# A change to a kernel

A Trainium2 kernel in Tile. Each change is traced through the code before it is run; then its result is given, and at the end why.

## The inputs

From the reference program:

~~~python
D_MODEL = 1024
BATCH = 1
SEQ = 1024
DEPTH = 1
GRID_W = 64
CTX_LEN = 256
N_HEADS_M = 4
D_MLSTM = 1024
HEAD_DIM_M = D_MLSTM // N_HEADS_M
MLSTM_CHUNK = 128
CONV_W = 3
N_GROUPS_S = 4
D_SGU = 1024
GROUP_DIM_S = D_SGU // N_GROUPS_S
SGU_CHUNK = 128
D_FF = 2816
N_MOD = 9
POS_BASE = 10000.0
F_BIAS_LO = 3.0
F_BIAS_HI = 6.0
EPS = 1e-6
PROJ_SIZES = (D_MLSTM, D_MLSTM, D_MLSTM, 4 * N_HEADS_M, D_MLSTM, D_SGU, D_SGU, D_MODEL, D_MODEL)
N_STATE_PIECES = 4
D_PROJ = sum(PROJ_SIZES)
kernel_name = 'hybrid_mlstm_sgu_macaron_block'
_drawn_inputs = setup_inputs
def setup_inputs(seed: int = 0) -> dict:
    key = jax.random.key(seed)
    ks = jax.random.split(key, 28)
    f32 = jnp.float32
    L = DEPTH
    def nrm(k, shape, s):
        return jax.random.normal(k, shape, f32) * s
    def gain(k, shape):
        return 1.0 + 0.05 * jax.random.normal(k, shape, f32)
    i_bias = nrm(ks[10], (L, 2, N_HEADS_M), 0.1)
    f_bias = jnp.linspace(F_BIAS_LO, F_BIAS_HI, N_HEADS_M, dtype=f32) + nrm(ks[11], (L, 2, N_HEADS_M), 0.1)
    return {
        'x': nrm(ks[0], (BATCH, SEQ, D_MODEL), 1.0),
        'c': nrm(ks[1], (BATCH, D_MODEL), 1.0),
        'ctx': nrm(ks[2], (BATCH, CTX_LEN, D_MODEL), 1.0),
        'c_ctx': nrm(ks[3], (D_MODEL,), 1.0),
        'w_ada': nrm(ks[4], (L, D_MODEL, N_MOD * D_MODEL), 0.5 * D_MODEL ** -0.5),
        'b_ada': nrm(ks[5], (L, N_MOD * D_MODEL), 0.01),
        'g_ffn1': gain(ks[6], (L, D_MODEL)),
        'w_ffn1_in': nrm(ks[7], (L, D_MODEL, 2 * D_FF), D_MODEL ** -0.5),
        'w_ffn1_out': nrm(ks[8], (L, D_FF, D_MODEL), D_FF ** -0.5),
        'g_mix': gain(ks[9], (L, D_MODEL)),
        'w_in': nrm(ks[12], (L, D_MODEL, D_PROJ), D_MODEL ** -0.5),
        'b_gates': jnp.stack([i_bias, f_bias], axis=2).reshape(L, 4 * N_HEADS_M),
        'conv_qk_w': nrm(ks[13], (L, CONV_W, 2 * D_MLSTM), CONV_W ** -0.5),
        'conv_qk_b': nrm(ks[14], (L, 2 * D_MLSTM), 0.01),
        'g_head': gain(ks[15], (L, D_MLSTM)),
        'g_sgu': gain(ks[16], (L, D_SGU)),
        'w_s': nrm(ks[17], (L, N_GROUPS_S, SGU_CHUNK, SGU_CHUNK), SGU_CHUNK ** -0.5),
        'b_s': 1.0 + nrm(ks[18], (L, N_GROUPS_S, SGU_CHUNK), 0.1),
        'w_branch_a': nrm(ks[19], (L, D_MLSTM, D_MODEL), D_MLSTM ** -0.5),
        'w_branch_b': nrm(ks[20], (L, D_SGU, D_MODEL), D_SGU ** -0.5),
        'w_out': nrm(ks[21], (L, D_MODEL, D_MODEL), D_MODEL ** -0.5),
        'g_ffn2': gain(ks[22], (L, D_MODEL)),
        'w_ffn2_in': nrm(ks[23], (L, D_MODEL, 2 * D_FF), D_MODEL ** -0.5),
        'w_ffn2_out': nrm(ks[24], (L, D_FF, D_MODEL), D_FF ** -0.5),
        'g_final': gain(ks[25], (D_MODEL,)),
    }
def setup_inputs(seed=0):
    import zlib
    import numpy as np
    out = dict(_drawn_inputs(seed))
    spreads = {}
    factors = {'ctx': 8.0,
     'c_ctx': 6.7,
     'b_ada': 7.727,
     'g_ffn1': 8.0,
     'g_mix': 5.962,
     'conv_qk_w': 63.08,
     'conv_qk_b': 64.0,
     'g_head': 64.0,
     'g_sgu': 8.0,
     'b_s': 6.049,
     'g_ffn2': 8.0}
    for name, (base, spread) in spreads.items():
        noise = np.random.default_rng([zlib.crc32(name.encode()), seed]).standard_normal(out[name].shape)
        drawn = base * np.exp(spread * noise) if base else spread * noise
        out[name] = __import__('jax').numpy.asarray(drawn.astype(out[name].dtype))
    for name, factor in factors.items():
        out[name] = (out[name] * factor).astype(out[name].dtype)
    return out
~~~

## The kernel

This version passes the check below. Parts that the changes do not touch are left out, as marked.

~~~python
from collections import deque
from contextlib import ExitStack
import numpy as np
import concourse.bass as bass
import concourse.tile as tile
from concourse import mybir
F32 = mybir.dt.float32
F32R = mybir.dt.float32r
I32 = mybir.dt.int32
AF = mybir.ActivationFunctionType
ALU = mybir.AluOpType
PSUM = bass.MemoryType.PSUM
DRAM = bass.MemoryType.DRAM
D = 1024
SEQ = 1024
CTX = 256
DFF = 2816
NH = 4
HD = 256
NKT = D // 128
NF = DFF // 128
EPS = 1e-6
BIG = 1e30
BLK1 = [3, 3, 3, 3, 3, 2, 2, 3]
OUT_DT = {3: 2, 2: 4}
NFP = NF // 2
VEC = {}
# ... lines 28 to 34 left out
NVEC = _o
COST = lambda f: getattr(f, 'cost', 512)
P0 = 2
MODG = lambda d: d % 2 == 0
def _weight_order():
    def ffn(w_in, w_out, blks, passes):
        f0 = pg = 0
        for bi, nf in enumerate(blks):
            for _ in range(passes if bi == 0 else 1):
                for f in range(2 * f0, 2 * (f0 + nf)):
                    yield w_in, f, 1024
            np_ = NKT // OUT_DT[nf]
            for _ in range(3 if bi == len(blks) - 1 else 1):
                for p in range(np_):
                    yield w_out, pg + p, OUT_DT[nf] * nf * 128
            pg += np_
            f0 += nf
    def panel(name, i, w=1024):
        for j in range(2):
            yield name, (i, j), w
# ... lines 55 to 71 left out
def build(tc, a, out):
    nc = tc.nc
    ctx = ExitStack()
    with ctx:
        _build(ctx, tc, nc, a, out)
def _build(ctx, tc, nc, a, out):
    V, S, G, T = nc.vector, nc.scalar, nc.gpsimd, nc.tensor
    def pool(name, **kw):
        return ctx.enter_context(tc.tile_pool(name=name, bufs=1, reuse_waits="tile", **kw))
# ... lines 81 to 86 left out
    wp = cw.enter_context(tc.tile_pool(name="w", bufs=1, reuse_waits="tile"))
    hsp = dr.tile([2, NKT, 128, 512], F32, name="hsp")
    ybsp = dr.tile([2, NKT, 128, 512], F32, name="ybsp")
    yasp = dr.tile([2, NKT, 128, 512], F32, name="yasp")
    osp = dr.tile([2, NKT, 128, 512], F32, name="osp")
    gsp = [dr.tile([2, NKT, 128, 512], F32, name=f"gsp{i}") for i in range(2)]
    scr = dr.tile([2, 64, 2, 128], F32, name="scr")
    vec = cp.tile([128, NVEC], F32, name="vec")
    nc.sync.dma_start(vec, a["vec"])
    cst = cp.tile([128, 5, 128], F32, name="cst")
# ... lines 97 to 99 left out
    ones = cp.tile([128, 128], F32, name="ones")
    G.memset(ones, 1.0)
    epst = cp.tile([128, 1], F32, name="epst")
    G.memset(epst, EPS)
    def vc(name, i):
        o = VEC[name][0] + i
        return vec[:, o:o + 1]
    def vs_(name):
        o, w = VEC[name]
        return vec[:, o:o + w]
    def t2(name, dt=F32, shape=(128, 512)):
        return tp.tile(list(shape), dt, name=name, tag="t2", bufs=12)
    def mm_ps(name):
        return ps.tile([128, 512], F32, name=name, tag="mm", bufs=4)
    def sm_ps(name):
        return ps.tile([128, 512], F32, name=name, tag="sm", bufs=4)
    def conv(src, w, tag="hl"):
        raw = wp.tile([128, w], F32, name="raw", tag="raw", bufs=2)
        nc.sync.dma_start(raw, src)
        hl = wp.tile([128, 2, w], F32R, name="hl", tag="hl", bufs=3)
        S.copy(hl[:, 0, :], raw)
        V.tensor_sub(hl[:, 1, :], raw, hl[:, 0, :].bitcast(F32))
        return hl
    class Weights:
        def __init__(self):
            self.order = deque(_weight_order())
            self.ready = deque()
            self.held = 0
        def load(self):
            n, i, w = self.order.popleft()
            src = a[n][i][:, :w] if n != "wv" else (a["wv0"][i[1]] if i[0] == 0 else a["wv"][i[0] - 1, i[1]])
            self.ready.append((n, i, conv(src, w)))
            self.held += 1
        def take(self, n, i):
            if not self.ready:
                self.load()
            n_, i_, hl = self.ready.popleft()
            assert (n, i) == (n_, i_)
            return hl
        def done(self, n=1):
            self.held -= n
            while self.order and self.held < 3:
                self.load()
    W = Weights()
    def split(hl, src):
        S.copy(hl[:, 0, :], src)
        V.tensor_sub(hl[:, 1, :], src, hl[:, 0, :].bitcast(F32))
    todo = deque()
    def nop():
        pass
    credit = [0]
    def pump(w):
        credit[0] = min(credit[0] + w, 512) if todo else 0
        while todo and credit[0] >= 512:
            f = todo.popleft()
            credit[0] -= COST(f)
            f()
    def flush():
        while todo:
            todo.popleft()()
    def mm3(pt, terms):
        n = len(terms) * 3
        i = 0
        for lh, ll, rh, rl in terms:
            for x, y in ((lh, rh), (lh, rl), (ll, rh)):
                T.matmul(pt, x, y, start=i == 0, stop=i == n - 1)
                i += 1
            pump(rh.shape[-1])
    def wk(hl, k, w=128, o=0):
        return hl[:, 0, o + k * w:o + (k + 1) * w], hl[:, 1, o + k * w:o + (k + 1) * w]
    NT = (512, 512, 256)
    def proj(pt, wl, hn, tb, sl=slice(None)):
        mm3(pt, [wk(wl, k) + (hn[tb][k][:, 0, sl], hn[tb][k][:, 1, sl]) for k in range(NKT)])
    def hnpage(tb, name):
        if tb == 2:
            return t2(name, F32R, (128, 2, 256))
        return hnp.tile([128, 2, 512], F32R, name=name, tag=f"pg{tb}", bufs=8)
    class Norm:
        act = False
        def __init__(self, h, nt, eng, alt=1):
            self.h, self.nt, self.eng, self.alt = h, nt, eng, alt
        def sq(self, d, first=None):
            nt = self.nt
            if d == 0 if first is None else first:
                self.acc = t2("acc")
                S.activation(self.acc[:, :nt], self.h[d], AF.Square)
            else:
                sq = t2("sq")
                S.activation(sq[:, :nt], self.h[d], AF.Square)
                (self.eng if d % self.alt == 0 else V).tensor_tensor(self.acc[:, :nt], self.acc[:, :nt], sq[:, :nt], ALU.add)
        def rstd(self):
            nj = self.nt // 128
            p4 = sm_ps("p4")
            for j in range(nj):
                T.matmul(p4[:, j:j + 1], self.acc[:, j * 128:(j + 1) * 128], ones[:, 0:1], start=True, stop=True)
            y = rsqrt(p4[:, :nj], nj, 1.0 / D, self.act)
            self.diag = t2("diag")
            for j in range(nj):
                V.tensor_scalar(self.diag[:, j * 128:(j + 1) * 128], ident, y[:, j:j + 1], None, ALU.mult)
        def bcast(self):
            rb = sm_ps("rb")
            T.matmul(rb[:, :self.nt], ones, self.diag[:, :self.nt], start=True, stop=True)
            self.rb = rb[:, :self.nt]
        def stat(self):
            for d in range(NKT):
                self.sq(d)
            self.rstd()
            self.bcast()
        def mod(self, d, sc, sh, hi, lo):
            t = t2("nt")[:, :self.nt]
            V.scalar_tensor_tensor(t, self.h[d], sc[:, d:d + 1], self.rb, ALU.mult, ALU.mult)
            if MODG(d):
                S.activation(t, t, AF.Identity, bias=sh[:, d:d + 1])
                S.copy(hi, t)
                G.tensor_tensor(lo, t, hi.bitcast(F32), ALU.subtract)
            else:
                S.activation(hi, t, AF.Identity, bias=sh[:, d:d + 1])
                V.scalar_tensor_tensor(lo, t, sh[:, d:d + 1], hi.bitcast(F32), ALU.add, ALU.subtract)
        def queue(self, sc, sh, pages, off=0, gap=(6, 4)):
            todo.extend([nop] * gap[0] + [self.rstd] + [nop] * gap[1] + [self.bcast])
            for d in range(NKT):
                def f(d=d):
                    pg = pages[d]
                    self.mod(d, sc, sh, pg[:, 0, off:off + self.nt], pg[:, 1, off:off + self.nt])
                todo.append(f)
        def inplace(self, d, sc, sh):
            t = self.h[d]
            V.scalar_tensor_tensor(t, t, sc[:, d:d + 1], self.rb, ALU.mult, ALU.mult)
            S.activation(t, t, AF.Identity, bias=sh[:, d:d + 1])
    class Factors:
        def __init__(self, lo, hi):
            self.lo, self.hi = lo, hi
            self.pages = {}
        def put(self, alloc, p, src):
            pg = alloc(p)
            split(pg, src)
            self.pages.setdefault(p, []).append(pg)
        def ready(self, p):
            return len(self.pages.get(p, ())) == 4
        def early(self, alloc, p, k):
            self.put(alloc, p, self.lo[k if p == 1 else k + 4])
        def late(self, alloc, half):
            x1, x2, y1, y2 = self.lo[:4], self.lo[4:], self.hi[:4], self.hi[4:]
            def sub(eng, dst, a_, b_):
                return lambda: eng.tensor_tensor(dst, a_, b_, ALU.subtract)
            def put(p, src):
                return lambda: self.put(alloc, p, src)
            res = []
            for k in range(4):
                res += half(k) + [sub(V, x1[k], y1[k], x1[k]), put(5, x1[k])]
            for k in range(4):
                res += half(k + 4) + [sub(V, x1[k], y2[k], x1[k]), put(6, x1[k]), sub(G, y1[k], y2[k], y1[k])]
            for k in range(4):
                res += [put(7, y1[k]), sub(G, x2[k], x2[k], x1[k])]
            res += [put(4, x2[k]) for k in range(4)]
            res += [put(3, y2[k]) for k in range(4)]
            return res
    SEQ = (1, 5, 6, 7, 2, 4, 3)
    HSEQ = (1, 2, 5, 6, 7, 4, 3)
    class Gate:
        def __init__(self, name, raw, ring, depth, sums, pairs, head):
            self.name, self.raw, self.ring, self.depth, self.sums, self.pairs = name, raw, ring, depth, sums, pairs
            fs = [f for kp in range(pairs) for f in (kp, kp + pairs)]
            self.head = fs[:head]
            self.steps = [(f, p) for p in HSEQ for f in self.head] + [(f, p) for f in fs[head:] for p in SEQ]
            self.order = deque(self.steps)
            self.ready = deque()
            self.held = 0
            self.s = {}
            self.u = {}
            self.g = {}
        def fill(self):
            while self.order and self.held < self.depth:
                self.load()
        def half(self, f, i):
            s = self.s.setdefault(f, {})
            if i not in s:
                s[i] = self.raw(f)
                nc.sync.dma_start(s[i], a[self.name][2 * f + i])
            return s[i][:, 0:512], s[i][:, 512:1024]
        def load(self):
            f, p = key = self.order.popleft()
            if p in (1, 2):
                src = self.half(f, 0)[p - 1]
                self.half(f, 1)
            else:
                a1, a2 = self.half(f, 0)
                b1, b2 = self.half(f, 1)
                s = self.s[f]
                if p == 5:
                    s["s1"] = self.sums("s1")
                    G.tensor_tensor(s["s1"], b1, b2, ALU.add)
                elif p == 6:
                    G.tensor_tensor(b1, a1, b1, ALU.subtract)
                    G.tensor_tensor(a1, s["s1"], a1, ALU.subtract)
                elif p == 3:
                    G.tensor_tensor(a2, a2, a1, ALU.subtract)
                src = {6: a1, 5: s["s1"], 7: b1, 4: b2, 3: a2}[p]
            hl = self.ring()
            split(hl, src)
            self.ready.append((key, hl))
            self.held += 1
            if p == 3:
                del self.s[f]
        def prod(self, pt, f, p, pages, first):
# ... lines 305 to 307 left out
            for k in range(4):
                sl = slice(k * 128, (k + 1) * 128)
                for x, y in ((0, 0), (0, 1), (1, 0)):
                    T.matmul(pt, hl[:, x, sl], pages[p][k][:, y, :], start=first and i == 0, stop=i == 11,
                             skip_group_check=not first)
                    i += 1
                pump(512)
            self.held -= 1
            self.fill()
        def step(self, f, p, pages, store):
            u = self.u.setdefault(f, {})
            bank = {1: "A", 2: "A", 6: "B", 7: "B", 4: "B", 5: "C", 3: "C"}[p]
            first = p in (1, 6, 5)
            if first:
                u[bank] = mm_ps("qa") if bank == "A" or bank == "B" and f in self.head else sm_ps("qb")
            pt = u[bank]
            self.prod(pt, f, p, pages, first)
            if p == 1:
                u["p1"] = t2("p1")
                S.copy(u["p1"], pt)
            elif p == 6:
                u["u1"] = t2("u1")
                V.tensor_add(u["u1"], u["p1"], pt)
            elif p == 7:
                u["y2"] = t2("y2")
                V.tensor_add(u["y2"], u["p1"], pt)
                V.tensor_add(u["y2"], u["y2"], u["C"])
            elif p == 2:
                u["x1"] = t2("x1")
                S.activation(u["x1"], pt, AF.Silu)
            elif p == 4:
                V.tensor_add(u["p1"], u["p1"], pt)
                V.tensor_mul(u["x1"], u["x1"], u["p1"])
            elif p == 3:
                x2 = u["u1"]
                V.tensor_add(x2, x2, pt)
                S.activation(x2, x2, AF.Silu)
                V.tensor_mul(x2, x2, u["y2"])
                self.out(f, u["x1"], x2, store)
                del self.u[f]
        def out(self, f, lo, hi, store):
            kp = f % self.pairs
            if f < self.pairs:
                self.g[kp] = lo, hi
                store(1, kp, lo)
                return
            lo1, hi1 = self.g.pop(kp)
            store(2, kp, lo)
            store(3, kp, hi)
            t1, t_2, t3, t4 = (t2("ft") for _ in range(4))
            V.tensor_sub(t1, hi1, lo1)
            store(5, kp, t1)
            V.tensor_sub(t_2, hi, t1)
            store(6, kp, t_2)
            G.tensor_tensor(t3, hi, hi1, ALU.subtract)
            store(7, kp, t3)
            G.tensor_tensor(t4, lo, t_2, ALU.subtract)
            store(4, kp, t4)
    OSEQ = (1, 2, 4, 7, 6, 5, 3)
    class Out:
        def __init__(self, name, raw, fsp, hlsp, graw, wring, gring, depth):
            self.name, self.raw, self.fsp, self.hlsp = name, raw, fsp, hlsp
            self.graw, self.wring, self.gring, self.depth = graw, wring, gring, depth
            self.order = deque((p, kp) for p in OSEQ for kp in range(NFP))
            self.rw = {}
            self.ready = deque()
        def fill(self):
            while self.order and len(self.ready) < self.depth:
                self.load()
        def page(self, f):
            if f not in self.rw:
                self.rw[f] = self.raw(f)
                nc.sync.dma_start(self.rw[f], a[self.name][f])
            return self.rw[f][:, 0:512], self.rw[f][:, 512:1024]
        def load(self):
            p, kp = self.order.popleft()
            if p in self.hlsp:
                g = self.gring()
                nc.sync.dma_start(g.bitcast(F32), self.hlsp[p][kp])
            else:
                g = self.graw()
                nc.sync.dma_start(g, self.fsp[p][kp])
            if p in (1, 2):
                src = self.page(kp if p == 1 else kp + NFP)[0]
            else:
                a11, a21 = self.page(kp)
                a12, a22 = self.page(kp + NFP)
                if p == 7:
                    V.tensor_tensor(a21, a11, a21, ALU.subtract)
                elif p == 6:
                    G.tensor_tensor(a11, a22, a11, ALU.subtract)
                elif p == 5:
                    G.tensor_tensor(a12, a12, a11, ALU.subtract)
                src = {4: a22, 7: a21, 6: a11, 5: a22, 3: a12}[p]
            w = self.wring()
            split(w, src)
            if p == 4:
                V.tensor_tensor(a22, a22, a21, ALU.add)
            if p not in self.hlsp:
                gr, g = g, self.gring()
                split(g, gr)
            self.ready.append((p, kp, w, g))
        def run(self, post):
            for p in OSEQ:
                grp = p not in (2, 3)
                if grp:
                    pts = [(sm_ps if p in (4, 6) else mm_ps)("po") for _ in range(4)]
                for kp in range(NFP):
                    p_, kp_, w, g = self.ready.popleft()
                    assert (p, kp) == (p_, kp_)
                    for m, pt in enumerate(pts):
                        sl = slice(m * 128, (m + 1) * 128)
                        for i, (x, y) in enumerate(((0, 0), (0, 1), (1, 0))):
                            T.matmul(pt, w[:, x, sl], g[:, y, :], start=grp and kp == 0 and i == 0,
                                     stop=kp == NFP - 1 and i == 2, skip_group_check=not grp)
                        pump(512)
                    self.fill()
                post(p, pts)
    def rsqrt(src, n, scale, act=False):
        x = cp.tile([128, 8], F32, name="rs_x", tag="rs_x", bufs=2)[:, :n]
        y = cp.tile([128, 8], F32, name="rs_y", tag="rs_y", bufs=2)[:, :n]
        z = cp.tile([128, 8], F32, name="rs_z", tag="rs_z", bufs=2)[:, :n]
# ... lines 430 to 440 left out
    sc2 = cp.tile([128, 2, 8], F32, name="sc2")
    S.activation(sc2[:, 0, :], vs_("c"), AF.Silu)
    S.activation(sc2[:, 1, :], vs_("c_ctx"), AF.Silu)
    mods = cp.tile([128, 9, 2, 8], F32, name="mods")
    cp.tile([128, 32], F32, name="pad")
    def ada_load(page, m, hf, k):
        pgt = page()
        o = m * 1024 + hf * 512
        nc.sync.dma_start(pgt, a["w_ada"][k, :, o:o + 512])
        return pgt
    def ada_acc(eng, acc, pgt, q, k, first):
        if eng is G:
            G.tensor_scalar(acc if first else pgt, pgt, sc2[:, q, k:k + 1], 0.0, ALU.mult, ALU.add)
            if not first:
                G.tensor_tensor(acc, acc, pgt, ALU.add)
        elif first:
            eng.tensor_scalar(acc, pgt, sc2[:, q, k:k + 1], 0.0, ALU.mult, ALU.add)
        else:
            eng.scalar_tensor_tensor(acc, pgt, sc2[:, q, k:k + 1], acc, ALU.mult, ALU.add)
    def ada_red(acc, red, hf):
        tr = t2("adtr")
        V.transpose(tr, acc)
        V.tensor_reduce(red[:, hf * 16:(hf + 1) * 16], tr.rearrange("p (b r) -> p b r", r=32),
                        mybir.AxisListType.X, ALU.add)
    def ada_fin(red, m, q):
        p8 = sm_ps("p8")
        T.matmul(p8[:, 0:32], grp4, red, start=True, stop=True)
        for r in range(4):
            sl = slice(32 * r, 32 * r + 32)
            V.tensor_add(mods[sl, m, q, :], p8[sl, 0:32].rearrange("p (d r) -> p d r", r=4)[:, :, r],
                         vs_("b_ada")[sl, m * 8:(m + 1) * 8])
    def ada_steps(page, accp, m, conds):
        reds = [cp.tile([128, 32], F32, name="adred", tag="adred", bufs=4) for _ in conds]
        for hf in range(2):
            accs = [accp.tile([128, 512], F32, name="adacc", tag=f"adacc{i}", bufs=1) for i in range(2)]
# ... lines 476 to 492 left out
    NQ = 4
    QW = 1024 // NQ
    QD = QW // 128
    KP = 512 // QW
    def ada_pages(qt):
        pages = []
        for kp in range(NKT // KP):
            pg = hnp.tile([128, KP, 2, QW], F32, name="adapg", tag=f"pg{1 - qt // 2}", bufs=8)
            for i in range(KP):
                src = a["w_ada"][kp * KP + i].rearrange("p (m c) -> p m c", m=9)[:, 0:2, qt * QW:(qt + 1) * QW]
                nc.sync.dma_start(pg[:, i], src)
            pages.append(pg)
        return pages
    def ada_mm(pages):
        pr = sm_ps("adr")
        for k in range(NKT):
            T.matmul(pr[0:2, 0:2 * QW], sc2[:, :, k], pages[k // KP][:, k % KP].rearrange("p m c -> p (m c)"),
                     start=k == 0, stop=k == NKT - 1)
        return pr
    def ada_out(qt, pr):
        row = t2("adrow", shape=(2, 2 * QW))
        S.copy(row, pr[0:2, 0:2 * QW])
        pc = sm_ps("adc")
        for i in range(2 * QD):
            T.matmul(pc[:, 2 * i:2 * i + 2], row[:, i * 128:(i + 1) * 128], ident[0:2, 0:2], start=True, stop=True)
        sl = slice(qt * QD, (qt + 1) * QD)
        bv = vs_("b_ada").rearrange("p (m d) -> p m d", m=9)
        for q in range(2):
            V.tensor_add(mods[:, 0:2, q, sl],
                         pc[:, 0:4 * QD].rearrange("p (m d q) -> p m d q", m=2, q=2)[:, :, :, q], bv[:, 0:2, sl])
            scale_mod(0, 1, q, "g_ffn1", sl)
    smod = cp.tile([128, 3, 2, 8], F32, name="smod")
    def scale_mod(i, m, q, g, sl=slice(0, 8)):
        V.scalar_tensor_tensor(smod[:, i, q, sl], mods[:, m, q, sl], 1.0, vs_(g)[:, sl], ALU.add, ALU.mult)
    hgate = cp.tile([128, 2, 2, 8], F32, name="hgate")
    def half_gate(i, m, q):
        V.tensor_scalar(hgate[:, i, q, :], mods[:, m, q, :], 0.5, None, ALU.mult)
    def ffn(hn, tbs, w_in, w_out, blks, h, gate, gpage, pieces, sq, after, hook=None, early=None):
# ... lines 531 to 567 left out
            def outp(dt, piece, hl, o):
                tb, off, nt = piece
                po = mm_ps("po")[:, :nt]
                sl = slice(off, off + nt)
                mm3(po, [wk(hl, f, 128, o) + (gp[f, tb][:, 0, sl], gp[f, tb][:, 1, sl]) for f in range(nf)])
                hv = h[tb][dt][:, sl]
                V.scalar_tensor_tensor(hv, po, gate(tb)[:, dt:dt + 1], hv, ALU.mult, ALU.add)
# ... lines 575 to 592 left out
    with ExitStack() as c1:
        fq = c1.enter_context(tc.tile_pool(name="ffn1q", bufs=1, reuse_waits="tile"))
        fp = c1.enter_context(tc.tile_pool(name="ffn1", bufs=1, reuse_waits="tile"))
        h = [[fp.tile([128, 512], F32, name="h", tag="h", bufs=16) for _ in range(NKT)] for _ in range(2)]
        h.append([fp.tile([128, 256], F32, name="hc", tag="hc", bufs=8) for _ in range(NKT)])
        def load_x(tb, ds_):
            for d in ds_:
                nc.sync.dma_start(h[tb][d], a["cT"][d] if tb == 2 else a["xT"][d, :, tb * 512:(tb + 1) * 512])
        def add_pos(tb, d):
            if tb == 2:
                return
            hv = h[tb][d].rearrange("p (r c) -> p r c", c=64)
            if d < 4:
                pv = pos[:, d * 16 + tb * 8:d * 16 + tb * 8 + 8].unsqueeze(2).to_broadcast([128, 8, 64])
            else:
                o = 64 + (d - 4) * 64
                pv = pos[:, o:o + 64].unsqueeze(1).to_broadcast([128, 8, 64])
            (G if d % 3 == 1 else V).tensor_tensor(hv, hv, pv, ALU.add)
        def gpage1(tb):
            if tb == 2:
                return fq.tile([128, 2, 256], F32R, name="gc", tag="gc", bufs=3)
            return fq.tile([128, 2, 512], F32R, name="g", tag="g", bufs=6)
        def adapg1():
            return fq.tile([128, 512], F32, name="adapg", tag="adapg", bufs=2)
        hn = [[hnpage(tb, "hn") for _ in range(NKT)] for tb in range(3)]
        pos = fq.tile([128, 320], F32, name="pos")
# ... lines 619 to 630 left out
        def mod0(n, tb, d):
            q = 1 if tb == 2 else 0
            n.mod(d, smod[:, 0, q, :], mods[:, 0, q, :], hn[tb][d][:, 0, :], hn[tb][d][:, 1, :])
        def sq0(n, tb, d):
            add_pos(tb, d)
            n.sq(d)
# ... lines 637 to 652 left out
        def it(f, *args):
            return lambda: f(*args)
        def step():
            next(bg)
        def slow(fs, every, off=0):
            for i, f in enumerate(fs):
                todo.append(f)
                if i % every == off:
                    todo.append(step)
        def early(nx, skip, every):
            fs = [nop] * skip + [it(sq0, ns[nx], nx, d) for d in range(8)] + [nop] * 4 + [ns[nx].rstd] + [nop] * 4
            fs += [ns[nx].bcast] + [it(mod0, ns[nx], nx, d) for d in range(8)]
            slow(fs, every)
        def early0():
            early(1, 6, 6)
        def early1():
            early(2, 0, 6)
        def early2():
            slow([nop] * 20, 3)
# ... lines 672 to 688 left out
        def hook(bi):
            if bi > 0:
                while not gate_done:
                    next(bg)
                if bi < len(BLK1) - 1:
                    slow([nop] * 16, 8, 7)
                else:
                    step()
                    step()
        hn2 = [None] * 3
        nj = {}
        def sq1(piece, dt):
            tb = piece[0]
            if dt == 0:
                nj[tb] = Norm(h[tb], NT[tb], G, 2)
            nj[tb].sq(dt)
            if tb < 2:
                nc.sync.dma_start(hsp[tb, dt], h[tb][dt])
        def after1(piece):
            tb = piece[0]
            q = 1 if tb == 2 else 0
            hn2[tb] = [hnpage(tb, "hn") for _ in range(NKT)]
            nj[tb].queue(smod[:, 1, q, :], mods[:, 3, q, :], hn2[tb])
# ... lines 712 to 714 left out
    with ExitStack() as c2:
        ma = c2.enter_context(tc.tile_pool(name="mixa", bufs=1, reuse_waits="tile"))
        mp = c2.enter_context(tc.tile_pool(name="mix", bufs=1, reuse_waits="tile"))
        bgB = ma.tile([128, 16], F32, name="bgB")
        nc.sync.dma_start(bgB, a["b_gates"].partition_broadcast(128))
        GN = ma.tile([128, 10, 16], F32, name="GN")
        Cst = [[mp.tile([128, 2, 257], F32, name="Cst", tag="C", bufs=8) for _ in range(NH)] for _ in range(2)]
        def v1pages(tag):
            pgs = [mp.tile([128, 4, 257], F32, name="v1", tag=tag, bufs=2) for _ in range(2)]
            for p_ in pgs:
                G.memset(p_[:, :, 256:257], 1.0)
            return pgs
        def vpanel(h_):
            w = 272 if h_ == 0 else 256
            return [W.take("wv", (h_, i)) for i in range(2)], w
        def vproj(pan, w, tb, i):
            pv = mm_ps("pv")
            terms = []
            for k in range(NKT):
                hl = pan[k // 4]
                pgs = hn[tb][k]
                sl = slice(i * 128, (i + 1) * 128)
                terms.append((pgs[:, 0, sl], pgs[:, 1, sl]) + wk(hl, k % 4, w))
            mm3(pv[:, :w], terms)
            return pv
        def gcols(pv, i):
            V.tensor_add(GN[:, i, :], pv[:, 256:272], bgB)
        def conv3(dst, pre, ct, n):
            o = VEC["conv_w"][0]
            w = [vec[:, o + j * 16 + ct:o + j * 16 + ct + 1] for j in range(3)]
            V.tensor_scalar(dst, pre[:, 1:1 + n], w[1], vc("conv_b", ct), ALU.mult, ALU.add)
            V.scalar_tensor_tensor(dst, pre[:, 0:n], w[0], dst, ALU.mult, ALU.add)
            V.scalar_tensor_tensor(dst, pre[:, 2:2 + n], w[2], dst, ALU.mult, ALU.add)
        def kq_pre(w, tbs, n):
            pre = mp.tile([128, 1026], F32, name="pre", tag="pre", bufs=1)[:, :n + 2]
            G.memset(pre[:, 0:1], 0.0)
            G.memset(pre[:, n + 1:n + 2], 0.0)
            o = 1
            for tb in tbs:
                pk = mm_ps("pk")
                proj(pk[:, :NT[tb]], w, hn, tb)
                S.copy(pre[:, o:o + NT[tb]], pk[:, :NT[tb]])
                o += NT[tb]
            return pre
        v1c = []
        ktc = [ma.tile([128, 4, 256], F32, name="ktc", tag="hm", bufs=2) for _ in range(2)]
        vpc = [ma.tile([128, 4, 257], F32, name="vpc", tag="qT", bufs=2) for _ in range(2)]
        for p_ in vpc:
            G.memset(p_[:, :, 256:257], 1.0)
        prec = [ma.tile([128, 4, 258], F32, name="prec", tag="kT", bufs=2) for _ in range(2)]
# ... lines 765 to 775 left out
        def kconv(ct):
            kT = t2("kTc")[:, :256]
            conv3(kT, prec[ct // 4][:, ct % 4, :], 8 + ct, 256)
            S.activation(kT, kT, AF.Silu)
            return kT
        def ktr(ct, kT):
            pts = [sm_ps("ptc")[:, 0:128] for _ in range(2)]
            for i in range(2):
                T.transpose(pts[i], kT[:, i * 128:(i + 1) * 128], ident)
            for i in range(2):
                V.tensor_copy(ktc[i][:, ct // 2, (ct % 2) * 128:(ct % 2 + 1) * 128], pts[i])
# ... lines 787 to 804 left out
        v1 = [ma.tile([128, 4, 257], F32, name="v1", tag="v1h", bufs=2) for _ in range(2)]
# ... lines 806 to 831 left out
        R = t2("R", shape=(128, 2, 128))
        V.tensor_copy(R, rp[:, 0:256].rearrange("p (a b) -> p a b", a=2))
        Q = mp.tile([128, 5, 128], F32, name="Q", tag="pre", bufs=1)
# ... lines 835 to 843 left out
        GR = t2("GR", shape=(1, 256))
# ... lines 845 to 849 left out
            def sel(x):
                return x[:, 0:40].rearrange("p (i h) -> p h i", h=4)[:, h_, :]
# ... lines 852 to 872 left out
        mc = gm.tile([128, 2], F32, name="mc")
        V.tensor_copy(mc, pc[:, 0:2])
        decB = gm.tile([128, 128], F32, name="decB")
# ... lines 876 to 881 left out
        COL = gm.tile([128, 3, 128], F32, name="COL")
# ... lines 883 to 888 left out
        CB = t2("CB", shape=(128, 320))
# ... lines 890 to 900 left out
        RB = t2("RB", shape=(64, 2, 128))
# ... lines 902 to 904 left out
        def row(d, i, h_):
            return 64 * d + 4 * i + h_
        def wvt(d, i, h_, vsl):
            wv = mp.tile([128, 257], F32, name="wv", tag="wv", bufs=4)
            r = row(d, i, h_)
            G.tensor_scalar(wv, vsl, COL[:, 2, r:r + 1], None, ALU.mult)
            return wv
        def state(d, i, h_, ksl, vsl, first):
            wv = wvt(d, i, h_, vsl)
            r = row(d, i, h_)
            for kt in range(2):
                pu = sm_ps("pu")
                T.matmul(pu[:, 0:257], ksl[:, kt * 128:(kt + 1) * 128], wv, start=True, stop=True)
                C = Cst[d][h_][:, kt, :]
                if first:
                    S.copy(C, pu[:, 0:257])
                else:
                    V.scalar_tensor_tensor(C, C, decB[:, r:r + 1], pu[:, 0:257], ALU.mult, ALU.add)
# ... lines 923 to 928 left out
        def kq(wname, ct, cidx):
            w = W.take(wname, ct)
            pre = kq_pre(w, [0, 1], 1024)
            W.done()
            tag = "kT" if wname == "wk" else "qT"
            kT = ma.tile([128, 1024], F32, name=tag, tag=tag, bufs=2)
            conv3(kT, pre, cidx, 1024)
            S.activation(kT, kT, AF.Silu)
            return kT
        for h_ in range(NH):
            if h_ > 0:
                v1 = [ma.tile([128, 4, 257], F32, name="v1", tag="v1h", bufs=2) for _ in range(2)]
# ... lines 941 to 948 left out
            ktok = [mp.tile([128, 4, 256], F32, name="ktok", tag="ktok", bufs=2) for _ in range(2)]
# ... lines 950 to 958 left out
            P = {}
# ... lines 960 to 969 left out
                    def rows(q):
                        return scr[d].rearrange("(i h) q t -> h i q t", h=4)[h_, 2 + 4 * hf:6 + 4 * hf, q, :].partition_broadcast(128)
# ... lines 972 to 985 left out
            hm = [ma.tile([128, 4, 256], F32, name="hm", tag="hm", bufs=2) for _ in range(2)]
            mv = mp.tile([128, 8, 2], F32, name="mv", tag="mv", bufs=2)
            done = set()
            for t in range(8):
                for d in range(2):
# ... lines 991 to 994 left out
                    qi = mp.tile([128, 2, 128], F32, name="qi", tag="qi", bufs=4)
# ... lines 996 to 1003 left out
                    dn = mp.tile([128, 1], F32, name="dn", tag="dn", bufs=4)
# ... lines 1005 to 1011 left out
                    else:
                        V.scalar_tensor_tensor(hmv, pn[:, 0:256], dn, hmv, ALU.mult, ALU.add)
                        st = mp.tile([128, 6], F32, name="st", tag="st", bufs=2)
# ... lines 1015 to 1019 left out
            for hf in range(2):
                for nn in range(4):
                    n = hf * 4 + nn
                    V.tensor_scalar(hm[hf][:, nn, :], hm[hf][:, nn, :], mv[:, n, 0:1], rs[:, n:n + 1], ALU.subtract, ALU.mult)
            for c_ in range(2):
                ct = 2 * h_ + c_
# ... lines 1026 to 1049 left out
    with ExitStack() as c3:
        sp_ = c3.enter_context(tc.tile_pool(name="sgu", bufs=1, reuse_waits="tile"))
        def mpage(name, dt=F32, shape=(128, 1024)):
            return sp_.tile(list(shape), dt, name=name, tag="m", bufs=10)
        wsT = sp_.tile([128, 4, 128], F32, name="wsT")
        nc.sync.dma_start(wsT, a["wsT"].rearrange("p (g t) -> p g t", g=4))
        bsB = sp_.tile([128, 4, 128], F32, name="bsB")
        nc.sync.dma_start(bsB, a["b_s"].rearrange("a (g t) -> a g t", g=4).partition_broadcast(128))
        vn = [mpage("vn") for _ in range(8)]
        stv = sp_.tile([128, 8, 4, 6], F32, name="stv")
# ... lines 1060 to 1067 left out
        mvv = sp_.tile([128, 8, 2], F32, name="mvv")
        for i in range(8):
            V.bn_aggr(mvv[:, i, :], stv[:, i])
        ms = sp_.tile([128, 8], F32, name="ms")
# ... lines 1072 to 1096 left out
        def load_split(src):
            pages = [[None] * NKT for _ in range(2)]
            for tb in range(2):
                for k in range(NKT):
                    r_ = t2("ld")
                    nc.sync.dma_start(r_, src[tb, k])
                    pages[tb][k] = hnpage(tb, "yp")
                    split(pages[tb][k], r_)
            return pages
        def branch(y, wname, gi, fin):
            for dt in range(NKT):
                w = W.take(wname, dt)
                for tb in range(2):
                    gt = t2("gt")
                    nc.sync.dma_start(gt, gsp[gi][tb, dt])
                    S.activation(gt, gt, AF.Sigmoid)
                    pp = mm_ps("ppb")
                    proj(pp, w, y, tb)
                    if tb == 1:
                        W.done()
                    fin(dt, tb, gt, pp)
        yb = load_split(ybsp)
        m = [mpage("m") for _ in range(NKT)]
        def fin_b(dt, tb, gt, pp):
            V.tensor_mul(m[dt][:, tb * 512:(tb + 1) * 512], gt, pp)
        branch(yb, "w_b", 1, fin_b)
        ya = load_split(yasp)
        def fin_a(dt, tb, gt, pp):
            V.tensor_mul(gt, gt, pp)
            mv_ = m[dt][:, tb * 512:(tb + 1) * 512]
            V.tensor_add(mv_, mv_, gt)
        branch(ya, "w_a", 0, fin_a)
        mixp = [[None] * NKT for _ in range(2)]
        for tb in range(2):
# ... lines 1131 to 1133 left out
    fx = ctx.enter_context(tc.tile_pool(name="fx", bufs=1, side="right", reuse_waits="tile"))
    ch = ExitStack()
    h2p = ch.enter_context(tc.tile_pool(name="h2", bufs=1, side="right", reuse_waits="tile"))
    h2 = [[h2p.tile([128, 512], F32, name="h2", tag="h2", bufs=16) for _ in range(NKT)] for _ in range(2)]
    for tb in range(2):
        for d in range(NKT):
            nc.sync.dma_start(h2[tb][d], hsp[tb, d])
    def fxpage(name, dt=F32R, shape=(128, 2, 512)):
        return fx.tile(list(shape), dt, name=name, tag="fx", bufs=12)
    def fpage(p):
        if p in (1, 2):
            return hnpage(0, "fa")
        return hnpage(1, "fb") if p in (5, 6) else fxpage("fc")
    F = Factors(h2[0], h2[1])
    m7, m6 = smod[:, 2, 0, :], mods[:, 6, 0, :]
    s1s = [fx.tile([128, 2, 512], F32, name="s1s", tag="fx", bufs=12) for _ in range(2)]
    s1v = deque(pg[:, i, :] for pg in s1s for i in range(2))
    HEAD = 3
    q = Gate("w2i", lambda f: fxpage("rawh", F32, (128, 1024)), None, 4, lambda n: s1v.popleft(), NFP, HEAD)
    for i in (1, 0):
        for f in q.head:
            q.half(f, i)
    with cw:
        n3 = [Norm(h2[tb], 512, V) for tb in range(2)]
        for tb in range(2):
            for dt in range(NKT):
                w = W.take("w_o", dt)
                pp = mm_ps("pwo")
                proj(pp, w, mixp, tb)
                W.done()
                hv = h2[tb][dt]
                V.scalar_tensor_tensor(hv, pp, mods[:, 5, 0, dt:dt + 1], hv, ALU.mult, ALU.add)
                n3[tb].sq(dt)
                nc.sync.dma_start(hsp[tb, dt], hv)
            if tb == 0:
                todo.extend([nop] * 4 + [n3[0].rstd] + [nop] * 4 + [n3[0].bcast])
                for p in (1, 2):
                    for k in range(4):
                        todo.append(lambda k=k, p=p: n3[0].inplace(k if p == 1 else k + 4, m7, m6))
                        todo.append(lambda k=k, p=p: F.early(fpage, p, k))
        flush()
    with ExitStack() as c4:
        xp = c4.enter_context(tc.tile_pool(name="x", bufs=1, reuse_waits="tile"))
        def xpage(tag, name, shape=(128, 1024), dt=F32):
            return xp.tile(list(shape), dt, name=name, tag=tag, bufs=4)
        ringn = [0, None]
        def ring():
            i = ringn[0]
            ringn[0] += 1
            if ringn[1] is None or i % 9 < 4:
                return xpage("ring", "ring", (128, 2, 512), F32R)
            return ringn[1].tile([128, 2, 512], F32R, name="ring", tag="ring2", bufs=5)
        HLP = (3, 5, 6)
        fsp = {p: dr.tile([NFP, 128, 512], F32, name=f"fsp{p}") for p in SEQ if p not in HLP}
        hlsp = {p: dr.tile([NFP, 128, 2, 512], F32, name=f"fsp{p}") for p in HLP}
        def store(p, kp, t):
            if p in HLP:
                pg = rg.tile([128, 2, 512], F32R, name="fhl", tag="sums_h", bufs=2)
                split(pg, t)
                nc.sync.dma_start(hlsp[p][kp], pg.bitcast(F32))
            else:
                nc.sync.dma_start(fsp[p][kp], t)
        q.ring = ring
        q.raw = lambda f: xpage("raw", "rawq")
        q.fill()
        n1_ = n3[1]
        todo.extend([n1_.rstd] + [nop] * 3 + [n1_.bcast])
        todo.extend(F.late(fpage, lambda k: [lambda: n1_.inplace(k, m7, m6)]))
        for f, p in q.steps:
            while not F.ready(p):
                todo.popleft()()
            if p == 3 and ringn[1] is None:
                ch.close()
                rg = c4.enter_context(tc.tile_pool(name="rg", bufs=1, side="right", reuse_waits="tile"))
                ringn[:] = [0, rg]
                q.depth = 9
                q.sums = lambda n: rg.tile([128, 512], F32, name=n, tag="sums", bufs=2)
            q.step(f, p, F.pages, store)
        h3 = []
        def hpage(d):
            if d < 2:
                return rg.tile([128, 1024], F32, name="h3", tag="sums_h", bufs=2)
            return fxpage("h3", F32, (128, 1024))
        def rawpage(f):
            if f < 4 or 12 <= f < 16:
                return hnp.tile([128, 1024], F32, name="rw", tag="pg0", bufs=8)
            if f < 12:
                return hnp.tile([128, 1024], F32, name="rw", tag="pg1", bufs=8)
            return fxpage("rw", F32, (128, 1024))
        o = Out("w2o", rawpage, fsp, hlsp, lambda: xpage("raw", "graw", (128, 512)),
                lambda: xpage("ring", "wring", (128, 2, 512), F32R),
                lambda: rg.tile([128, 2, 512], F32R, name="gring", tag="ring2", bufs=5), 4)
        o.fill()
# ... lines 1227 to 1231 left out
        warm = cp.tile([128, 1], F32, name="warm")
# ... lines 1233 to 1237 left out
        X, Y = [None] * 4, [None] * 4
        def acc(tb, d, src):
            V.scalar_tensor_tensor(hv[tb][d], src, gate[:, d:d + 1], hv[tb][d], ALU.mult, ALU.add)
        def put(tb, d, pool_):
            n_ = nj[tb]
            o_ = t2("fo")
            if pool_:
                S.activation(o_, n_.h[d], AF.Copy, scale=vc("g_final", d))
                G.tensor_tensor(o_, o_, n_.rs, ALU.mult)
            else:
                V.scalar_tensor_tensor(o_, n_.h[d], vc("g_final", d), n_.rb, ALU.mult, ALU.mult)
            nc.sync.dma_start(out[d, :, tb * 512:(tb + 1) * 512], o_)
        def copy_rb(n_):
            n_.rs = t2("rbs")
            S.copy(n_.rs, n_.rb)
        def later(fs, cost):
            for f in fs:
                f.cost = cost
                todo.append(f)
        def post(p, pts):
            ms = list(enumerate(pts))
            if p == 1:
                for m, pt in ms:
                    X[m] = t2("px")
                    S.copy(X[m], pt)
            elif p == 2:
                later([lambda m=m, pt=pt: acc(0, m, pt) for m, pt in ms], 2048)
            elif p == 4:
                later([lambda m=m, pt=pt: acc(0, m + 4, pt) for m, pt in ms], 2048)
            elif p == 7:
                for m, pt in ms:
                    Y[m] = t2("py")
                    S.copy(Y[m], pt)
            elif p == 6:
                S.activation(warm, epst, AF.Sqrt)
                later([lambda m=m, pt=pt: V.tensor_add(X[m], X[m], pt) for m, pt in ms], 1024)
                later([lambda m=m: V.tensor_add(Y[m], Y[m], X[m]) for m in range(4)], 1024)
                for m in range(4):
                    later([lambda m=m: acc(0, m + 4, Y[m]), lambda m=m: nj[0].sq(m + 4, m == 0)], 768)
                for m in range(4):
                    later([lambda m=m: acc(1, m, X[m]), lambda m=m: nj[0].sq(m, False)], 768)
            elif p == 5:
                flush()
                for m, pt in ms:
                    V.tensor_add(Y[m], Y[m], pt)
                todo.extend([nop, nj[0].rstd])
                for m in range(4):
                    later([lambda m=m: acc(1, m + 4, Y[m]), lambda m=m: nj[1].sq(m + 4, m == 0)], 1024)
                todo.extend([nj[0].bcast, lambda: copy_rb(nj[0])])
                later([lambda d=d: put(0, d, d % 4 < P0) for d in range(NKT)], 1536)
            elif p == 3:
                flush()
                for m, pt in ms:
                    acc(1, m, pt)
# ... lines 1292 to 1296 left out
                for d in range(NKT):
                    put(1, d, d % 3 == 1)
        o.run(post)
def _tiles(w):
    k, n = w.shape
    return np.ascontiguousarray(w.reshape(k // 128, 128, n // 128, 128).transpose(2, 1, 0, 3)).reshape(n // 128, 128, k)
def _panels(w):
    k, n = w.shape
    return np.ascontiguousarray(w.reshape(2, 4, 128, n).transpose(0, 2, 1, 3)).reshape(2, 128, 4 * n)
def _outpages(w, blks):
    res = []
    f0 = 0
    for nf in blks:
        b = w[f0 * 128:(f0 + nf) * 128].reshape(nf, 128, 8, 128).transpose(1, 2, 0, 3)
        ndt = OUT_DT[nf]
        for p in range(8 // ndt):
            pg = np.ascontiguousarray(b[:, p * ndt:(p + 1) * ndt]).reshape(128, ndt * nf * 128)
            full = np.zeros((128, 1024), w.dtype)
            full[:, :pg.shape[1]] = pg
            res.append(full)
        f0 += nf
    return np.stack(res)
def _cols(v):
    return np.ascontiguousarray(v.reshape(-1, 128).T)
# ... lines 1321 to 1324 left out
    def A(v):
        return np.asarray(v)
# ... lines 1327 to 1379 left out
def kernel(**inputs):
# ... lines 1381 to 1385 left out
    for name, v in arrs.items():
        arrays[f"in_{name}_dram"] = v
        args[name] = nc.dram_tensor(f"in_{name}_dram", v.shape, mybir.dt.from_np(v.dtype), kind="ExternalInput").ap()
    out = nc.dram_tensor("out_0_dram", (8, 128, 1024), F32, kind="ExternalOutput").ap()
# ... lines 1390 to 1395 left out
~~~

## The check

Each version is built for the chip and then run in the instruction-level simulator with its race detector on. The run must end, and the outputs must be finite and agree with the reference within bounds. A version can fail by a data race, a semaphore race, a deadlock, NaN or inf, wrong values, a read of memory that it has not written, or a refusal by the build. The simulator fills memory that was never written with NaN and refuses most reads of bytes that still belong to an earlier tile. Tile gives a tile its slot at its first write; tiles of one tag take their slots in the order in which the code first writes them, while other ready work may be reordered; a deadlock over slots is found when the kernel is built. The race detector takes semaphore waits and drains, with what follows from them, as order. Queue order serves between TensorE's matmuls and transposes, except in the row-tile case below; on another engine it does not order a compute instruction's write after an earlier compute instruction's read, whatever the distance. It also counts as data races, when nothing orders them, two engines on one PSUM bank and 32-partition quadrant, reads included; two matmuls from different row tiles of one tiling mode into one bank and quadrant; and two Pool instructions in which different Q7 cores both read or both write the same 16 partitions, the cores being counted from each operand's start partition. A wait on an engine's compute instruction covers its earlier compute instructions. Most reads of SBUF or PSUM bytes last written under another tensor's name are refused, padding included.

## Change 1, to the kernel above

~~~diff
--- before.py
+++ after.py
@@ -248,13 +248,14 @@
             for k in range(4):
                 res += half(k) + [sub(V, x1[k], y1[k], x1[k]), put(5, x1[k])]
             for k in range(4):
-                res += half(k + 4) + [sub(V, x1[k], y2[k], x1[k]), put(6, x1[k]), sub(G, y1[k], y2[k], y1[k])]
+                res += half(k + 4) + [sub(V, x1[k], y2[k], x1[k]), put(6, x1[k])]
             for k in range(4):
-                res += [put(7, y1[k]), sub(G, x2[k], x2[k], x1[k])]
-            res += [put(4, x2[k]) for k in range(4)]
+                res += [sub(V, y1[k], y2[k], y1[k]), put(7, y1[k])]
+            for k in range(4):
+                res += [sub(V, x2[k], x2[k], x1[k]), put(4, x2[k])]
             res += [put(3, y2[k]) for k in range(4)]
             return res
-    SEQ = (1, 5, 6, 7, 2, 4, 3)
+    SEQ = (1, 6, 5, 7, 2, 4, 3)
     HSEQ = (1, 2, 5, 6, 7, 4, 3)
     class Gate:
         def __init__(self, name, raw, ring, depth, sums, pairs, head):
@@ -286,10 +287,10 @@
                 a1, a2 = self.half(f, 0)
                 b1, b2 = self.half(f, 1)
                 s = self.s[f]
-                if p == 5:
+                if p in (5, 6) and "s1" not in s:
                     s["s1"] = self.sums("s1")
                     G.tensor_tensor(s["s1"], b1, b2, ALU.add)
-                elif p == 6:
+                if p == 6:
                     G.tensor_tensor(b1, a1, b1, ALU.subtract)
                     G.tensor_tensor(a1, s["s1"], a1, ALU.subtract)
                 elif p == 3:
@@ -352,17 +353,13 @@
                 store(1, kp, lo)
                 return
             lo1, hi1 = self.g.pop(kp)
-            store(2, kp, lo)
-            store(3, kp, hi)
             t1, t_2, t3, t4 = (t2("ft") for _ in range(4))
-            V.tensor_sub(t1, hi1, lo1)
-            store(5, kp, t1)
-            V.tensor_sub(t_2, hi, t1)
-            store(6, kp, t_2)
-            G.tensor_tensor(t3, hi, hi1, ALU.subtract)
-            store(7, kp, t3)
-            G.tensor_tensor(t4, lo, t_2, ALU.subtract)
-            store(4, kp, t4)
+            def sub(eng, d, x, y):
+                return lambda: eng.tensor_tensor(d, x, y, ALU.subtract)
+            def st(p, t):
+                return lambda: store(p, kp, t)
+            todo.extend([sub(V, t1, hi1, lo1), st(5, t1), nop, sub(V, t_2, hi, t1), st(2, lo), st(6, t_2), nop,
+                         sub(G, t3, hi, hi1), st(7, t3), st(3, hi), nop, sub(G, t4, lo, t_2), st(4, t4)])
     OSEQ = (1, 2, 4, 7, 6, 5, 3)
     class Out:
         def __init__(self, name, raw, fsp, hlsp, graw, wring, gring, depth):
@@ -1150,9 +1147,7 @@
     s1v = deque(pg[:, i, :] for pg in s1s for i in range(2))
     HEAD = 3
     q = Gate("w2i", lambda f: fxpage("rawh", F32, (128, 1024)), None, 4, lambda n: s1v.popleft(), NFP, HEAD)
-    for i in (1, 0):
-        for f in q.head:
-            q.half(f, i)
+    heads = [(f, i) for i in (0, 1) for f in q.head]
     with cw:
         n3 = [Norm(h2[tb], 512, V) for tb in range(2)]
         for tb in range(2):
@@ -1161,6 +1156,8 @@
                 pp = mm_ps("pwo")
                 proj(pp, w, mixp, tb)
                 W.done()
+                if tb == 1 and heads:
+                    q.half(*heads.pop(0))
                 hv = h2[tb][dt]
                 V.scalar_tensor_tensor(hv, pp, mods[:, 5, 0, dt:dt + 1], hv, ALU.mult, ALU.add)
                 n3[tb].sq(dt)
~~~

### Trace

**Step 1. Hunks.**
1. `Factors.late`: the `y1` subtraction moves from G, just after `put(6)`, to V, just before `put(7)`. The `x2` subtraction moves from G to V, just before `put(4)`. Pages go to tags `pg1` and `fx`.
2. `SEQ` goes from (1,5,6,...) to (1,6,5,...). This touches the order of banks B and C (tag `sm`).
3. `Gate.load`: `s1` is made by whichever of 5 or 6 comes first (tags `sums`, `fx`).
4. `Gate.out`: the subtractions and stores of the second member of a pair go to `todo`. Touches t2 tiles, `sums_h` pages (bufs 2), `fsp` and `hlsp`.
5. `heads` replaces the six early raw loads (tag `fx`, bufs 12).
6. Those loads are issued in the `w_o` loop at tb == 1.

**Step 2. Does `late` still form the same factors?**
`x1 = x1 - y1` goes to page 5, then `x1 = y2 - x1` to page 6. New: `y1 = y2 - y1` to 7, `x2 = x2 - x1` to 4, `y2` to 3. Nothing writes `y2` or rewrites `x1` in between, so each operand holds the value it held before. V on fp32 SBUF tiles is legal. The values are unchanged.

**Step 3. Does the `fx` tag still rotate?**
There are 12 slots: 6 `rawh`, 2 `s1s`, then four pages each for 7, 4 and 3. The list has 5 + 12 + 12 + 8 + 8 + 4 = 49 entries; the old one was 5+12+16+8+4+4 = 49. Each step pumps four.
- The `s1s` pages are first written at gate loads 6 and 8, after steps 2 and 4 (entries 12 and 20 popped). `put(7)` starts at entry 31, so both `s1s` writes precede it.
- `put(4)` comes at entries 39, 41, 43, 45. The first two take the `s1s` slots, whose last reads are in loads up to index 11, after step 7.
- The last two wait for `rawh` half 1, released by the loads (f,4) from index 15. Those loads need ring slots from earlier steps and no page 4, and they precede the step (0,4).
- Page 3 takes the remaining raws, all loaded by step (0,3).
No cycle arises here.

**Step 4. Is `s1` right when 6 comes first?**
For a non-head f at p = 6: `s1 = b1 + b2`, then `b1 = a1 - b1`, then `a1 = s1 - a1`. At p = 5 the name is present and `src` is `s1`, not rewritten. For a head, 5 comes first and 6 finds it. `sums` has two slots and one f is between 6 and 5 at a time. At the first p = 3 step the four held loads are (0,3), (11,3), (1,3), (12,1). The load (12,6) therefore comes after `q.sums` has been replaced, and `s1v` gave three views out of four. All operands start at partition 0, so the Q7 cores do not cross. This closes.

**Step 5. Banks in the order 1,6,5,7,2,4,3.**
6 opens B with `first`, 5 opens C, 7 adds to B, and `y2` reads `u["C"]` after 5. B and C are separate tiles, with two of four `sm` tiles per f. `u1` reads B before 7 adds to it, and Tile's dependencies hold that. The `prod` lines are partly left out; the printed start flag depends only on `first` and `i`.

**Step 6. Early raw loads.**
`heads` has six entries: (0,0), (11,0), (1,0), (0,1), (11,1), (1,1). The tb == 1 loop has eight trips, so all are popped by dt = 5, before `q.raw` is replaced and before `q.fill()`. `fpage` for 1 and 2 uses `pg0`, not `fx`. Every raw page has a DMA before its first read.

**Step 7. Deferred stores in a middle pair.**
f = 11 finishes at its p = 3 step and pushes 13 entries. `rg` exists, since it is opened before the first p = 3 step. `late` is empty by then (18 steps × 4 = 72 > 49). The 13 entries last about 3.25 steps and the next out of a second member is 14 steps later. The lambdas bind through the arguments of `sub` and `st`, local to one call.
t2 at that point: x1 and u1 of three heads, one `y2`, four `ft`, or 11 of 12. Then p1 and u1 of f = 12 come while stores finish. These waits are on V, G, S and DMA work that needs no new t2 beyond the four. This holds.

**Step 8. The last pair.**
`fs` ends in 10, 21, so the very last step is (21,3). In `step`, `self.prod` pumps first and `self.out` comes after. So all 13 entries are still in `todo` when the loop over `q.steps` ends, with no `flush()` printed there. Next is `o.fill()`, which reads `fsp[1][0..3]`, already stored by `store(1, kp, lo)`. The DRAM data of planes 2 to 7 for kp = 10 is written later, by `pump(512)` inside `o.run`: four entries per kp, so 13 are out by kp = 3 of plane 1. Load (2,10) has index 21, issued after about trip 17. No plane is read before its store in program order.

**Step 9. Which slots do those late stores need?**
`st(5, t1)`, `st(6, t_2)` and `st(3, hi)` each take
`rg.tile([128, 2, 512], F32R, name="fhl", tag="sums_h", bufs=2)`.
The same tag serves `hpage`: for d < 2, `rg.tile([128, 1024], F32, name="h3", tag="sums_h", bufs=2)`. The filling of `h3` is in lines 1227 to 1231, left out. What is printed limits it: `h3 = []` and `hpage` stand before `o.fill()`, and `acc` writes `hv[tb][d]` after the gap. The first `acc` reads the residual already there, so both pages must carry data by then. If they are written in the gap, they precede the first `fhl` of kp = 10, which waits for a pump inside `o.run`.

**Step 10. Can the `fhl` pages wait for a release?**
Tiles of one tag are first written in code order: h3[0], h3[1], then three `fhl`. Earlier `fhl` pages release after their DMAs, so h3 takes both slots. They are released only after their last reads: `acc(1, m, pt)` of plane 3 and the final `put(1, d, ...)`. Plane 3 accumulates on plane 5, and the loads for p = 6, 5, 3 at kp = 10 read `hlsp[p][10]`, written only from the waiting `fhl` pages. So `fhl` waits for h3, h3 for the final output, that for the matmuls of plane 6, and those for `fhl`. Before the change the stores were issued inside `out`, ahead of `h3`.

**Step 11. Weighing.**
The arithmetic, `s1`, the banks and `fx` all close. The one break is the order of first writes in `sums_h`: with the h3 pages filled in the unseen gap and no flush there, the cycle exists on every schedule and would be found when the kernel is built. The reservation is that a flush or a deferred fill in lines 1227 to 1231 cannot be excluded. The forecast is a deadlock over slots.

Verdict before the run: it deadlocks (chance of passing: 14 in 100).

### Result

The version deadlocked.

~~~text
DeadlockException: Deadlock detected!
Tile fhl_20498 (needed by I-20499, InstTensorCopy from kernel.py::145) is waiting for a slot of tag 'sums_h' of pool 'rg' (bufs=2); all of that tag's slots are held by h3_20462, h3_20465.
Tile wring_21671 (needed by I-21672, InstTensorCopy from kernel.py::145) is waiting for a slot of tag 'ring' of pool 'x' (bufs=4); all of that tag's slots are held by wring_21599, wring_21617, wring_21635, wring_21653.
If the tiles on a line above must be live at the same time, raise bufs= for their tag or give some of them another tag.
  line 1387, in kernel: with tile.TileContext(nc) as tc:
~~~

## Trying a fix

Steps 9 and 10 already found this: fhl_20498 is the waiting `fhl` page of `sums_h`, and h3_20462 and h3_20465 hold both slots. The wring_21671 line, with four `ring` pages held, is the stalled `Out` pipeline. A repair must drain `todo` before `h3`.

~~~diff
--- before.py
+++ after.py
@@ -1207,4 +1207,5 @@
                 q.sums = lambda n: rg.tile([128, 512], F32, name=n, tag="sums", bufs=2)
             q.step(f, p, F.pages, store)
+        flush()
         h3 = []
         def hpage(d):
~~~

With the flush, the three `fhl` pages of kp = 10 are written and stored before either `h3` page, and they release after their DMAs, as before the change. The stores also precede every load of `Out`. The four `ft` tiles then drain before the `px` tiles, so t2 has no new pressure. Earlier pairs still drain through later pumps, and the build already placed them. A hidden race or a numeric fault is the remaining, small risk. Chance of passing: 90 in 100.

The patched version passed the check.

The run confirms that the patched version passes; the patched version was not run on a chip. The patch cures the fault and keeps the change. It gives up only the overlap of the last pair's 13 entries with `Out`; earlier pairs stay deferred. "A repair must drain `todo` before `h3`" is too strong: a direct store for the last pair would also put its `fhl` pages first. No hunk was tested alone.

## Why change 1 failed

The deciding rule is in the check's text: tiles of one tag are first written in the order in which the code writes them. A short-lived page first written after two long-lived ones, with `bufs=2`, waits until one of them is released. Here each of them is released only after work that needs the waiting page, as step 10 traces. Before the change, `out` called `store` at once, so every `fhl` page of the loop stood ahead of `h3`, and its DMA was all that its release waited for.

On a chip. The build stops while the instructions are being ordered, so no program exists and nothing reaches a chip.

The trace in hindsight. The forecast was right, and steps 8 to 10 decided it.

Step 7 is false in "the next out of a second member is 14 steps later". Counting from 0, `(11, 3)` is step 19 and `(12, 3)` is step 27, so it is 8 steps later; 14 holds only for later pairs. The 13 entries drain in 3.25 steps either way, so its conclusion stands. Step 2 is false in "`x1 = x1 - y1` goes to page 5": `sub(V, x1[k], y1[k], x1[k])` computes `y1 - x1`. The change leaves that line alone, so its conclusion that the values are unchanged stands.

Steps 9 to 11 rested on the unprinted filling of `h3`. The message settles that doubt, since it names both `h3` pages as holders. The patched version passed with one drain added, which bears out step 11: nothing else in the change fails the check.

To carry over. When immediate stores are turned into entries of a deferred queue, check what is still queued after the last loop trip, and whether a later phase first writes long-lived tiles of the same tag before the queue drains. If those tiles take all the slots and their release depends on the queued entries, the build finds a deadlock; otherwise the entries only wait.
